# A change to a kernel

A Trainium2 kernel in raw Bass. Each change is traced through the code before it is run; then its result is given, and at the end why.

## The inputs

From the reference program:

~~~python
D_MODEL = 1024
BATCH = 1
SEQ = 128
DEPTH = 2
DEC_BATCH = 1
DEC_SEQ = 128
PAST_LEN = 128
GRID_W = 64
N_EVEN = (DEPTH + 1) // 2
N_ODD = DEPTH // 2
A_W = D_MODEL // 2
DH_A = 64
H_A = A_W // DH_A
NA_KH = 8
NA_KW = 16
QCB = 16
KCB = 32
NCB = GRID_W // QCB
B_W = D_MODEL // 2
DK = 128
DV = 128
H_B = B_W // DK
CONV_K = 3
CHUNK = 64
MIX_W = A_W + B_W
IN_COLS = 3 * A_W + 4 * B_W + 4 * H_B
POOL_WINDOWS = (2, 4, 8, 16)
POOL_G = D_MODEL // len(POOL_WINDOWS)
D_FF = 7 * D_MODEL // 2
N_EXP = 8
TOP_K = 2
EPS = 1e-6
NEG_INF = -1e30
kernel_name = 'hybrid_diffusion_prefix_step'
_drawn_inputs = setup_inputs
def setup_inputs(seed: int = 0) -> dict:
    key = jax.random.key(seed)
    keys = iter(jax.random.split(key, 40))
    def nrm(shape, scale):
        return jax.random.normal(next(keys), shape, jnp.float32) * scale
    d = D_MODEL
    dt = jnp.exp(jax.random.uniform(next(keys), (N_EVEN, 2, H_B), jnp.float32, math.log(1e-3), math.log(1e-1)))
    a_log = jnp.log(jax.random.uniform(next(keys), (N_EVEN, 2, H_B), jnp.float32, 1.0, 16.0))
    return {
        'x_prompt': nrm((BATCH, SEQ, d), 1.0),
        'x_sample': nrm((DEC_BATCH, DEC_SEQ, d), 1.0),
        'cache_k_ctx': nrm((DEC_BATCH, N_EVEN, PAST_LEN, H_A, DH_A), 1.0),
        'cache_v_ctx': nrm((DEC_BATCH, N_EVEN, PAST_LEN, H_A, DH_A), 1.0),
        'state_delta': nrm((DEC_BATCH, N_EVEN, 2, H_B, DK, DV), 0.1),
        'c': nrm((DEC_BATCH, d), 1.0),
        'c_ctx': nrm((d,), 1.0),
        'w_mod': nrm((DEPTH, d, 6 * d), 0.5 * d ** -0.5),
        'b_mod': nrm((DEPTH, 6 * d), 0.02),
        'norm_g': 1.0 + nrm((DEPTH, 2, d), 0.1),
        'final_g': 1.0 + nrm((d,), 0.1),
        'w_in': nrm((N_EVEN, d, IN_COLS), d ** -0.5),
        'conv_w': nrm((N_EVEN, CONV_K, 3 * B_W), CONV_K ** -0.5),
        'a_log': a_log,
        'dt_bias': dt + jnp.log(-jnp.expm1(-dt)),
        'rpb': nrm((N_EVEN, H_A, 2 * NA_KH - 1, 2 * NA_KW - 1), 0.1),
        'o_gain': 1.0 + nrm((N_EVEN, DV), 0.1),
        'w_out': nrm((N_EVEN, MIX_W, d), MIX_W ** -0.5),
        'ffn_gate': nrm((N_EVEN, d, D_FF), d ** -0.5),
        'ffn_up': nrm((N_EVEN, d, D_FF), d ** -0.5),
        'ffn_down': nrm((N_EVEN, D_FF, d), D_FF ** -0.5),
        'pool_w': nrm((N_ODD, len(POOL_WINDOWS), POOL_G, POOL_G), POOL_G ** -0.5),
        'pool_scale': 1.0 + nrm((N_ODD, d), 0.1),
        'w_router': nrm((N_ODD, d, N_EXP), d ** -0.5),
        'moe_gate': nrm((N_ODD, N_EXP, d, D_FF), d ** -0.5),
        'moe_up': nrm((N_ODD, N_EXP, d, D_FF), d ** -0.5),
        'moe_down': nrm((N_ODD, N_EXP, D_FF, d), D_FF ** -0.5),
    }
def setup_inputs(seed=0):
    import zlib
    import numpy as np
    out = dict(_drawn_inputs(seed))
    spreads = {}
    factors = {'rpb': 32.299, 'o_gain': 3.639, 'cache_k_ctx': 3.035}
    for name, (base, spread) in spreads.items():
        noise = np.random.default_rng([zlib.crc32(name.encode()), seed]).standard_normal(out[name].shape)
        drawn = base * np.exp(spread * noise) if base else spread * noise
        out[name] = __import__('jax').numpy.asarray(drawn.astype(out[name].dtype))
    for name, factor in factors.items():
        out[name] = (out[name] * factor).astype(out[name].dtype)
    return out
~~~

## The kernel

This version passes the check below. Parts that the changes do not touch are left out, as marked.

~~~python
from contextlib import ExitStack
import concourse.bass as bass
from concourse import mybir
F32 = mybir.dt.float32
R32 = mybir.dt.float32r
I32 = mybir.dt.int32
U32 = mybir.dt.uint32
BF16 = mybir.dt.bfloat16
ALU = mybir.AluOpType
ACT = mybir.ActivationFunctionType
AX = mybir.AxisListType
P = 128
D = 1024
KT = D // P
NB = 2
H_A, DH_A, A_W = 8, 64, 512
H_B, DK, B_W = 4, 128, 512
GRID_W = 64
# ... lines 19 to 23 left out
N_EXP = 8
# ... lines 25 to 28 left out
RAW = 6
SPLIT = 3
LEVELS = 7
MOD_FIRST = 4
MOD_WIN = 6
MOD_FFN = MOD_FIRST + MOD_WIN
WIN = 2 * MOD_FIRST
WOUT = WIN + 14 + 2 * MOD_WIN
FFN = WOUT + 4
FFN_CHUNK = 6 + 4
MOE = FFN + 4 + 4 + FFN_CHUNK * (NC - 1) + 2
UNROLL = 3
UNITS_E = 6 * NC
assert MOD_FFN + 2 * NC == 24 and (NC - 1) % UNROLL == 0
assert FFN_CHUNK * UNROLL % RAW == 0 and MOE % RAW == 0 and UNITS_E % RAW == 0
WIN_ORDER = (("b", 3), ("b", 4), ("b", 5), ("aq", 0), ("ak", 1), ("av", 2), ("z", 6))
SEMS = """LT_saved L_beta L_masked L_turned ab_saved ab_turned acc_added acc_zeroed act_step attnT_saved
attn_masked attn_turned band_ready band_scaled beta_ready bias_loaded bias_masked cache_loaded
cols_saved consts_ready conv_done conv_mid conv_sum counts_turned csil_ready csplit_ready ct_ready
decay_ready diag_ready diff_ready dve_step egc_ready finalg_loaded g_ready gates_saved gates_turned
# ... lines 49 to 57 stand in the diff
weights_used x1_tmp x_loaded x_updated xg_hi xg_lo xn_ready xn_turned xx_saved xx_turned yT_hi
yT_lo y_hi y_lo y_ready y_stored y_turned yb_ready yp_ready yss_ready ystd_ready z_gained zr_ready""".split()
def win_unit(i, h=0):
# ... lines 61 to 63 left out
def ffn_unit(u):
    return FFN + 8 + FFN_CHUNK * u
def rep(ap, axis, n):
    shape = list(ap.shape)
    shape.insert(axis, n)
    return ap.unsqueeze(axis).broadcast_to(shape)
def build(nc, x_prompt, x_sample, cache_k, cache_v, state0, c, c_ctx, w_mod, b_mod, norm_g, final_g,
# ... lines 71 to 74 left out
    with top:
# ... lines 76 to 78 left out
        raw_full = [top.enter_context(nc.semaphore(f"raw_full{i}")) for i in range(RAW)]
        ps = top.enter_context(nc.psum_tensor("ps", [P, 8, 512], F32))
# ... lines 81 to 84 left out
        ident = sbuf(top, "ident", [P])
        ones = sbuf(top, "ones", [P])
        eps = sbuf(top, "eps", [1])
# ... lines 88 to 105 left out
        tri = sbuf(mixer, "tri", [4, P])
        lev = sbuf(mixer, "lev", [LEVELS, 2, P], BF16)
        b_ch = sbuf(mixer, "b_ch", [12, 256])
        R = sbuf(mixer, "R", [16, P])
# ... lines 110 to 114 left out
        bias = sbuf(mixer, "bias", [H_A, P])
# ... lines 116 to 122 left out
        sm = sbuf(mixer, "sm", [24, 16])
# ... lines 124 to 135 left out
        T = [sbuf(work, f"T{i}", [16, P]) for i in range(7)]
        work.close()
        decay, attn, LT, CTa, X, XT, M1 = T
# ... lines 139 to 141 left out
        diag = sbuf(tail, "diag", [4, 4, P])
# ... lines 143 to 175 left out
        finalg = diag[:, 0:2].rearrange("p a k n -> p (a k n)")
# ... lines 177 to 179 left out
        def load(sp, n, k, src, first=False):
            if not first:
                sp.wait_ge(s["lo_ready"], n - RAW + 1)
            sp.dma_start(raw[:, k % RAW], src).then_inc(raw_full[k % RAW], 16)
        def split_hi(act, n, k, turn):
            act.wait_ge(raw_full[k % RAW], 16 * turn)
            act.wait_ge(s["weights_used"], n + 1)
            nc.scalar.activation(w_hi[:, k % SPLIT], raw[:, k % RAW], ACT.Copy).then_inc(s["hi_ready"], 1)
        def split_lo(dve, n, k):
            dve.wait_ge(s["hi_ready"], n + 1)
            nc.vector.tensor_tensor(w_lo[:, k % SPLIT], raw[:, k % RAW], w_hi[:, k % SPLIT].bitcast(F32),
                                    ALU.subtract).then_inc(s["lo_ready"], 1)
# ... lines 192 to 195 left out
        def multiply(pe, n, k, xh, xl, kt0, banks, start, stop):
            pe.wait_ge(s["lo_ready"], n + 1)
            for i, (b, bank) in enumerate(banks):
                cut = slice(b * P, b * P + P)
# ... lines 200 to 277 left out
        def _(pool):
            steps = [0]
            def step(ins):
                steps[0] += 1
                ins.then_inc(s["pool_step"], 1)
                pool.wait_ge(s["pool_step"], steps[0])
# ... lines 284 to 290 left out
            nc.gpsimd.tensor_tensor(fold[:, :], ident[:, 0:2], ident[:, 2:4], ALU.add).then_inc(s["consts_ready"], 1)
# ... lines 292 to 296 left out
            pool.sem_inc(s["tri_ready"], 1)
            step(nc.gpsimd.memset(rev[:, :], 0.0))
            for r in range(NROW):
                cut = slice(r * GRID_W, (r + 1) * GRID_W)
                keep(rev[cut, cut], [[1, GRID_W]], 1 - GRID_W, 1, fill=1.0, op=ALU.not_equal)
            step(nc.gpsimd.memset(lev[:, :, :, :], 0.0))
            for l in range(LEVELS):
                h = 1 << l
                v = lev[:, l].rearrange("p d (b r) -> p d b r", r=2 * h)
# ... lines 306 to 313 left out
            for r in range(NROW):
                v = bias[r * GRID_W:(r + 1) * GRID_W].rearrange("p h (r c) -> p (h r) c", r=NROW)
# ... lines 316 to 319 left out
            pool.wait_ge(s["g_ready"], 1)
            pool.wait_ge(s["mod_cols_saved"], MOD_FFN)
            nc.gpsimd.tensor_copy(attn[:, :, :], rep(sm[:, 8], 2, P)).then_inc(s["grep_ready"], 1)
# ... lines 323 to 350 stand in the diff
                    nc.gpsimd.tensor_tensor(ct[:, 8 * b:8 * b + 8].rearrange("p (d h) n -> p d h n", d=2),
                                            LT[:, 8 * b:8 * b + 8].rearrange("p (d h) n -> p d h n", d=2),
                                            rep(lev[:, l], 2, H_B), ALU.mult).then_inc(s["ct_ready"], 1)
            pool.wait_ge(s["m1_turned"], 20)
            pool.wait_ge(s["kdf_ready"], 1)
            pool.wait_ge(s["ktok_saved"], 1)
            for d in range(2):
                nc.gpsimd.tensor_tensor(CTa[:, 4 * d:4 * d + 4], b_ch[:, 8:10].rearrange("p a (c n) -> p (a c) n", n=P),
                                        rep(sm[:, 13, 4 * d:4 * d + 4], 2, P), ALU.mult).then_inc(s["kd_ready"], 1)
# ... lines 360 to 362 left out
            def gates(i):
                pool.wait_ge(s["mod_cols_saved"], (MOD_FFN, MOD_FFN + 1, MOD_FFN + NC, MOD_FFN + NC)[i])
                if i == 2:
                    pool.wait_ge(s["pgate_ready"], 1)
                gate = pgate if i == 2 else mcol[:, i // 2, 24 * (i % 2) + 16:24 * (i % 2) + 24]
                if i:
                    pool.wait_ge(s["gates_turned"], i)
                for b in range(NB):
                    for h in range(2):
                        nc.gpsimd.tensor_tensor(diag[:, 2 * b + h], rep(ident[:, :], 1, 4),
                                                rep(gate[:, 4 * h:4 * h + 4, b], 2, P), ALU.mult)\
                            .then_inc(s["diag_ready"], 1)
# ... lines 375 to 393 left out
        def _(act):
            steps = [0]
            def step(ins):
                steps[0] += 1
                ins.then_inc(s["act_step"], 1)
                act.wait_ge(s["act_step"], steps[0])
            def fetch(dst, src, name):
                act.dma_start(dst, src).then_inc(s[name], 16)
# ... lines 402 to 419 left out
            def copy_row(n, m, j, bank):
                act.wait_ge(s["weights_used"], used(n))
                nc.scalar.activation(m[0:4, j], ps[0:4, bank, :], ACT.Copy).then_inc(s["mod_rows_copied"], 1)
            def norm(i):
# ... lines 424 to 432 left out
                nc.scalar.activation(std[:, :], var[:, :], ACT.Sqrt).then_inc(s["std_ready"], 1)
            def modulate(m, i, hTf, hTh=None):
                for b in range(NB):
                    act.wait_ge(s["xn_turned"], 2 * m + b + 1)
                    for t in range(4, KT):
                        last = nc.scalar.activation(hTf[:, t, b * P:b * P + P], ps[:, 4 + 2 * b + t // 4, (t % 4) * P:(t % 4 + 1) * P],
                                                    ACT.Identity, scale=scp[:, i, t, b:b + 1],
                                                    bias=mcol[:, i // 2, 24 * (i % 2) + t, b:b + 1])
# ... lines 441 to 456 left out
            def copy_proj(i):
# ... lines 458 to 468 left out
                nc.scalar.activation(out, src, ACT.Copy, scale=scale).then_inc(s["proj_saved"], 1)
# ... lines 470 to 487 left out
            nc.scalar.activation(sm[:, 4], sm[:, 3], ACT.Ln, bias=1.0).then_inc(s["softplus_l"], 1)
            def conv_tmp(t):
                return (LT if t < 8 else CTa)[:, 2 * (t % 8):2 * (t % 8) + 2]
            act.wait_ge(s["mod_cols_saved"], MOD_FFN)
            for t in range(12):
                nc.scalar.activation(conv_tmp(t), b_ch[:, t], ACT.Identity, scale=conv_cols[:, 1, t:t + 1])\
                    .then_inc(s["conv_mid"], 1)
            act.wait_ge(s["k_turned"], 1)
            nc.scalar.activation(kcT[:, :, :], ps[:, 4].rearrange("p (a n) -> p a n", n=P), ACT.Copy).then_inc(s["k_saved"], 1)
            nc.scalar.activation(kc[:, :], ps[:, 5], ACT.Copy).then_inc(s["k_saved"], 1)
# ... lines 498 to 500 left out
            for j in range(3):
                act.wait_ge(s["conv_sum"], 12 + 4 * j + 4)
                nc.scalar.activation(b_ch[:, 4 * j:4 * j + 4], (LT[:, 8 * j:8 * j + 8] if j < 2 else CTa[:, 0:8])
# ... lines 504 to 507 left out
            nc.scalar.activation(R.rearrange("p (a c) n -> p a (c n)", c=2), b_ch[:, 0:8], ACT.Square).then_inc(s["sq_ready"], 1)
            act.wait_ge(s["gc_saved"], 1)
            nc.scalar.activation(sm[:, 12], sm[:, 10], ACT.Exp).then_inc(s["egc_ready"], 1)
# ... lines 511 to 516 stand in the diff
            for b in range(NB):
                act.wait_ge(s["diff_ready"], b + 1)
                nc.scalar.activation(decay[:, 8 * b:8 * b + 8], decay[:, 8 * b:8 * b + 8], ACT.Exp, scale=-1.0)\
                    .then_inc(s["decay_ready"], 1)
            for i in range(3):
# ... lines 522 to 536 stand in the diff
                    nc.scalar.activation(M1[:, 4 * g:4 * g + 4].rearrange("p a n -> p (a n)"), ps[:, g], ACT.Copy)\
                        .then_inc(s["m1_saved"], 1)
            for g in range(4):
                act.wait_ge(s["vnew_turned"], g + 1)
                nc.scalar.activation(M1[:, 4 * g:4 * g + 4].rearrange("p a n -> p (a n)"), ps[:, g], ACT.Copy)\
                    .then_inc(s["vnew_saved"], 1)
            act.wait_ge(s["o_b_turned"], 2)
            nc.scalar.activation(y[:, 0, 512:1024], ps[:, 4], ACT.Copy).then_inc(s["ob0_ready"], 1)
            act.wait_ge(s["state_turned"], 1)
            nc.scalar.activation(CTa[:, 8:16].rearrange("p (a c) n -> p a (c n)", c=4), ps[:, 0:2, :], ACT.Copy)\
# ... lines 547 to 550 left out
            nc.scalar.activation(sm[:, 16, 0:8], sm[:, 15, 0:8], ACT.Sqrt).then_inc(s["ystd_ready"], 1)
            def save_gate(i):
                act.wait_ge(s["gates_turned"], i + 1)
                if i:
                    act.wait_ge(s["x_updated"], i)
                nc.scalar.activation(gate_bc.rearrange("p b (h n) -> p (b h) n", n=512), ps[:, 0:4, :], ACT.Copy)\
                    .then_inc(s["gates_saved"], 1)
            act.wait_ge(s["y_turned"], 2)
            act.wait_ge(s["state_stored"], 48)
# ... lines 560 to 566 stand in the diff
            modulate(1, 1, hTf1, hTh1)
            def ffn_split(n, k, turn, count):
                for i in range(count):
                    split_hi(act, n + i, k + i, turn + (k + i) // RAW + 1)
# ... lines 571 to 574 left out
            def ffn_boundary(n, k, turn, c):
                ffn_split(n, k, turn, 3)
                for b in range(NB):
                    act.wait_ge(s["h_turned"], NB * c + b + 1)
                    nc.scalar.activation(hcTh[:, :, b * P:b * P + P], ps[:, 2 * b, :].rearrange("p (t n) -> p t n", n=P),
# ... lines 580 to 586 stand in the diff
                for u in range(UNROLL):
                    k = ffn_unit(u)
                    n = k + FFN_CHUNK * UNROLL * r
                    turn = FFN_CHUNK * UNROLL // RAW * r
                    ffn_split(n, k, turn, 2)
                    copy_row(n - 1, m41, 1, 1)
                    ffn_split(n + 2, k + 2, turn, 2)
                    ffn_silu(n + 1)
                    ffn_split(n + 4, k + 4, turn, 2)
                    ffn_boundary(n + 6, k + 6, turn, UNROLL * r + u + 1)
            ffn_split(MOE - 2, MOE - 2, 0, 2)
            copy_row(MOE - 3, m41, 1, 1)
            save_gate(1)
            norm(2)
            fetch(poolw[:, :, :], pool_w[0].rearrange("g (t p) n -> p (g t) n", p=P), "poolw_loaded")
            save_gate(2)
# ... lines 603 to 609 stand in the diff
                nc.scalar.activation(htok_h[:, b], ps[:, 4 + 2 * b:6 + 2 * b, :], ACT.Copy).then_inc(s["htok_hi"], 1)
            act.wait_ge(s["route_dd"], 1)
            nc.scalar.activation(rt[:, 5, :, 1:2], rt[:, 5, :, 0:1], ACT.Exp).then_inc(s["route_exp"], 1)
            def save_gathered(q, cnt):
                act.wait_ge(s["gathered_hi"], cnt)
                nc.scalar.activation(hTh1[:, :, q * P:q * P + P].rearrange("p (a c) n -> p a c n", c=4),
                                     ps[:, 6:8, :].rearrange("p a (c n) -> p a c n", n=P), ACT.Copy).then_inc(s["xg_hi"], 1)
            def save_result(n_last):
                act.wait_ge(s["weights_used"], used(n_last))
                nc.scalar.activation(yh.rearrange("p (a n) -> p a n", n=512), ps[:, 2:4, :], ACT.Copy).then_inc(s["y_hi"], 1)
            def expert(n0, turn0, hbase, q, j):
                def save_hidden(cnt):
                    act.wait_ge(s["h_turned"], cnt + 1)
                    nc.scalar.activation(hcTh[:, :, 0:P], ps[:, 4, :].rearrange("p (t n) -> p t n", n=P), ACT.Copy)\
# ... lines 624 to 627 left out
                def chunk(cc, peeled):
                    m = n0 + 6 * cc - 2
                    for k in range(6):
# ... lines 631 to 634 left out
                        split_hi(act, m + k, 4 + k, turn0 + cc + (4 + k) // RAW)
                        if k == 3:
                            gate_silu(m + 1)
                for k in range(4):
                    split_hi(act, n0 + k, k, turn0 + 1)
# ... lines 640 to 645 left out
                    chunk(cc, 0)
                split_hi(act, n0 + UNITS_E - 2, 4, turn0 + NC)
                save_hidden(hbase + NC - 1)
# ... lines 649 to 654 stand in the diff
                with act.Fori(0, N_EXP // 2) as e2:
                    for q in range(2):
                        j = p * N_EXP + e2 * 2 + q
                        expert(MOE + UNITS_E * j, MOE // RAW + NC * j, NB * NC + NC * j, q, j)
# ... lines 659 to 661 left out
        def _(dve):
            steps = [0]
            VT = nc.vector.tensor_tensor
            def step(ins):
                steps[0] += 1
                ins.then_inc(s["dve_step"], 1)
                dve.wait_ge(s["dve_step"], steps[0])
# ... lines 669 to 681 left out
            def save_cols(count, bank, f, chunks=1):
                dve.wait_ge(s["mod_cols_turned"], count + 1)
                VT(mcol_all[:, bass.ds(4 * f, 4 * chunks), :],
                   ps[:, bank, 0:8 * chunks].rearrange("p (k b) -> p k b", b=NB),
                   rep(flat(bcol)[:, bass.ds(4 * f, 4 * chunks)], 2, NB), ALU.add).then_inc(s["mod_cols_saved"], 1)
            def scales(i, saved):
                dve.wait_ge(s["mod_cols_saved"], saved)
# ... lines 689 to 744 left out
            nc.vector.scalar_tensor_tensor(col(8).rearrange("p (b n) -> p b n", b=NB), col(7).rearrange("p (b n) -> p b n", b=NB),
                                           -1.0, rep(sm[:, 5, 0:8], 1, NB), ALU.mult, ALU.mult).then_inc(s["g_ready"], 1)
# ... lines 747 to 762 left out
            for b in range(NB):
                dve.wait_ge(s["gcrow_turned"], b + 1)
                for d in range(2):
                    cut = slice(8 * b + 4 * d, 8 * b + 4 * d + 4)
                    last = VT(decay[:, cut], ps[:, 6 + d].rearrange("p (h n) -> p h n", n=P),
                              rep(sm[:, 10, cut], 2, P), ALU.subtract)
                step(last)
                nc.vector.tensor_scalar(decay[:, 8 * b:8 * b + 8], decay[:, 8 * b:8 * b + 8], 0.0, None, ALU.max)\
                    .then_inc(s["diff_ready"], 1)
            PR = (X[:, 0:8], X[:, 8:16], XT[:, 0:8])
            mx = sm[:, 18:21].rearrange("p a (c n) -> p (a c) n", n=8)
            den = sm[:, 21:23].rearrange("p a (c n) -> p (a c) n", n=8)
            dve.wait_ge(s["bias_masked"], 1)
            for i in range(3):
                dve.wait_ge(s["scores_turned"], i + 1)
                nc.vector.tensor_reduce(mx[:, i], ps[:, 2 * i:2 * i + 2, :].rearrange("p a (c n) -> p (a c) n", n=P),
                                        AX.X, ALU.max).then_inc(s["mx_ready"], 1)
            dve.wait_ge(s["mx_ready"], 3)
            step(VT(mx[:, 3], mx[:, 1], mx[:, 2], ALU.max))
# ... lines 782 to 793 stand in the diff
                    last = VT(y[:, b, 0:512].rearrange("p (a r n) -> p a r n", r=2, n=DH_A)[:, :, par],
# ... lines 795 to 811 stand in the diff
            dve.wait_ge(s["egc_ready"], 1)
            for d in range(2):
                last = VT(R[:, 8 + 4 * d:12 + 4 * d], bank(6 + d), rep(sm[:, 12, 8 + 4 * d:12 + 4 * d], 2, P), ALU.mult)
            step(last)
            for d in range(2):
# ... lines 817 to 835 stand in the diff
                VT(XT[:, cut], rep(ident[:, :], 1, 4), XT[:, cut], ALU.subtract).then_inc(s["xx_saved"], 1)
            with dve.Fori(0, LEVELS - 1) as l:
                dve.wait_ge(s["xx_saved"], 4 * l + 4)
                for g in range(4):
                    cut = slice(4 * g, 4 * g + 4)
# ... lines 841 to 846 stand in the diff
            step(last)
            yb1 = y[:, 1, 512:1024].rearrange("p (h n) -> p h n", n=P)
            step(VT(yb1, bank(5), R[:, 0:4], ALU.add))
            step(VT(yb1, yb1, R[:, 4:8], ALU.add))
            dve.wait_ge(s["ob0_ready"], 1)
            for b in range(NB):
                yb = y[:, b, 512:1024].rearrange("p (h n) -> p h n", n=P)
                last = VT(R[:, 8 + 4 * b:12 + 4 * b], yb, yb, ALU.mult)
            step(last)
            step(nc.vector.tensor_reduce(sm[:, 14, 0:8], R[:, 8:16], AX.X, ALU.add))
            nc.vector.tensor_scalar(sm[:, 15, 0:8], sm[:, 14, 0:8], 1.0 / DK, EPS, ALU.mult, ALU.add).then_inc(s["yss_ready"], 1)
            dve.wait_ge(s["ystd_ready"], 1)
            dve.wait_ge(s["z_gained"], 1)
            step(nc.vector.reciprocal(sm[:, 17, 0:8], sm[:, 16, 0:8]))
            for b in range(NB):
                yb = y[:, b, 512:1024].rearrange("p (h n) -> p h n", n=P)
                last = VT(yb, yb, rep(sm[:, 17, 4 * b:4 * b + 4], 2, P), ALU.mult)
            step(last)
            VT(y[:, :, 512:1024], y[:, :, 512:1024], z[:, :, :], ALU.mult).then_inc(s["yb_ready"], 1)
            for b in range(NB):
# ... lines 867 to 873 stand in the diff
            def update(i, n_last):
                dve.wait_ge(s["gates_saved"], i + 1)
                if n_last is not None:
# ... lines 877 to 884 left out
            update(0, FFN - 1)
            norm(1)
            modulate(1, 1, hTf1, hTh1, hTl1)
            def ffn_lo(n, k, count):
                for i in range(count):
                    split_lo(dve, n + i, k + i)
# ... lines 891 to 895 left out
            def ffn_boundary(n, k, c, first=False):
                ffn_lo(n, k, 2)
                if not first:
                    save_cols(MOD_FFN + c - 1, 1, MOD_FFN + 2 * (c - 1), 2)
                for b in range(NB):
                    dve.wait_ge(s["hc_hi"], NB * c + b + 1)
# ... lines 902 to 908 stand in the diff
                for u in range(UNROLL):
                    k = ffn_unit(u)
                    n = k + FFN_CHUNK * UNROLL * r
                    ffn_lo(n, k, 6)
                    ffn_hidden(n + 3, UNROLL * r + u + 1)
                    ffn_boundary(n + 6, k + 6, UNROLL * r + u + 1)
            ffn_lo(MOE - 2, MOE - 2, 2)
# ... lines 916 to 919 left out
            VT(pgate[:, :, :], mcol[:, 1, 16:24], rep(pscale_cols, 2, NB), ALU.mult).then_inc(s["pgate_ready"], 1)
            dve.wait_ge(s["counts_turned"], 1)
            step(nc.vector.reciprocal(tmp[:, 0], ps[:, 3]))
            step(VT(flat(band), flat(band), tmp[:, 0], ALU.mult))
            VT(band[:, :, :], band[:, :, :], rep(ident[:, :], 1, 4), ALU.subtract).then_inc(s["band_scaled"], 1)
            norm(2)
            for b in range(NB):
                dve.wait_ge(s["pooled"], b + 1)
                VT(hTf1[:, :, b * P:b * P + P], ps[:, 2 * b:2 * b + 2, :].rearrange("p a (c n) -> p (a c) n", n=P),
                   rep(scp[:, 2, :, b], 2, P), ALU.mult).then_inc(s["yp_ready"], 1)
# ... lines 930 to 933 left out
            dve.wait_ge(s["logits_turned"], 1)
# ... lines 935 to 947 left out
            dve.sem_inc(s["mask_ready"], 1)
# ... lines 949 to 956 left out
            dve.wait_ge(s["pos_turned"], 1)
            step(nc.vector.scalar_tensor_tensor(rt[:, 11].rearrange("p b e -> p (b e)"), ps[:, 1, 0:16], 1.0,
                                                rt[:, 7].rearrange("p b e -> p (b e)"), ALU.add, ALU.mult))
            for q in range(NB):
                cut = slice(N_EXP * q, N_EXP * q + N_EXP)
# ... lines 962 to 1039 left out
            dve.wait_ge(s["gates_saved"], 4)
# ... lines 1041 to 1045 left out
            dve.wait_ge(s["finalg_loaded"], 16)
# ... lines 1047 to 1050 left out
        def _(pe):
            MM = nc.tensor.matmul
            def turn(out, src, n=P):
                return nc.tensor.transpose(out, src, ident[0:n, 0:n])
            pe.sem_inc(s["weights_used"], SPLIT)
            pe.wait_ge(s["consts_ready"], 1)
            pe.wait_ge(s["rows_loaded"], 96)
            turn(ps[:, 7, 0:92], rowsA[0:92, :], 92).then_inc(s["rows_turned"], 1)
            turn(ps[:, 6, 128:224], rowsB[0:96, :], 96).then_inc(s["rows_turned"], 1)
# ... lines 1060 to 1067 left out
            def mod_cols(m, slots, bank):
# ... lines 1069 to 1072 left out
                last.then_inc(s["mod_cols_turned"], 1)
# ... lines 1074 to 1080 left out
            for f in range(MOD_FIRST + 1):
                if f < MOD_FIRST:
                    if f == 3:
                        pe.wait_ge(s["mod_rows_copied"], 1)
                    mod_product(mod_unit(f), mod_unit(f), csp, f % 3)
                if f:
                    pe.wait_ge(s["mod_rows_copied"], f)
                    if f >= 2:
                        pe.wait_ge(s["mod_cols_saved"], f - 1)
# ... lines 1090 to 1097 left out
            for i, (kind, _) in enumerate(WIN_ORDER):
# ... lines 1099 to 1101 left out
                if i >= 2:
                    pe.wait_ge(s["proj_saved"], i - 1)
# ... lines 1104 to 1123 left out
                if i:
                    pe.wait_ge(s["mod_rows_copied"], f)
                if i < MOD_WIN:
                    mod_product(mod_unit(f), mod_unit(f), csp, 2)
                if i:
                    pe.wait_ge(s["mod_cols_saved"], f - 1)
                    mod_cols(m4, [(f - 1) % 3], 3)
            pe.wait_ge(s["proj_saved"], 7)
            pe.wait_ge(s["mod_cols_saved"], MOD_FFN)
# ... lines 1133 to 1139 left out
            pe.wait_ge(s["tri_ready"], 1)
# ... lines 1141 to 1144 left out
            MM(ps[:, 6, 16:32], ones[:, :], sm[:, 8], start=True, stop=True).then_inc(s["gc_turned"], 1)
            def scores(q_blk, kT, k0, bank0, biased):
                if biased:
                    for par in range(2):
                        MM(ps[:, bank0 + par, :], rev[:, :], bias.rearrange("p (a r) n -> p r a n", r=2)[:, par], start=True, stop=False)
                for a in range(4):
                    for par in range(2):
                        rowsl = slice(64 * par, 64 * par + 64)
# ... lines 1153 to 1162 left out
            for b in range(NB):
                if b:
                    pe.wait_ge(s["diff_ready"], b)
# ... lines 1166 to 1171 stand in the diff
            for i in range(3):
# ... lines 1173 to 1179 stand in the diff
                    cut = slice(h * DH_A, h * DH_A + DH_A)
                    last = MM(ps[:, b, cut], PT[b][:, at], vA[:, b, cut], start=True, stop=b == 0)
# ... lines 1182 to 1200 stand in the diff
            last.then_inc(s["v_turned"], 1)
            for h in range(H_B):
                last = turn(ps[:, 6, h * P:h * P + P], tile(1, h, 0))
            last.then_inc(s["ktok_turned"], 1)
            pe.wait_ge(s["ktok_saved"], 1)
            for d in range(2):
# ... lines 1207 to 1220 stand in the diff
                for half in range(2):
                    l = 2 * r + half
                    ct = (CTa, decay)[half]
                    def m1(g):
# ... lines 1225 to 1227 left out
                        for i in range(4 * g, 4 * g + 4):
                            last = MM(ps[:, g, (i % 4) * P:(i % 4 + 1) * P], ct[:, i], X[:, i], start=True, stop=True)
                        last.then_inc(s["m1_turned"], 1)
                    def xx(g):
                        pe.wait_ge(s["m1_saved"], 4 * l + g + 1)
                        pe.wait_ge(s["xx_saved"], 4 * l + g + 3)
                        for i in range(4 * g, 4 * g + 4):
                            cut = slice((i % 4) * P, (i % 4 + 1) * P)
                            MM(ps[:, 4 + 2 * (g % 2), cut], XT[:, i], M1[:, i], start=True, stop=True)
                            last = MM(ps[:, 5 + 2 * (g % 2), cut], M1[:, i], XT[:, i], start=True, stop=True)
# ... lines 1238 to 1261 left out
            last.then_inc(s["qs_turned"], 1)
# ... lines 1263 to 1276 left out
            def gates(i):
                for q in range(4):
                    pe.wait_ge(s["diag_ready"], 4 * i + q + 1)
                    last = MM(ps[:, q, :], ones[:, :], diag[:, q].rearrange("p a n -> p (a n)"), start=True, stop=True)
                last.then_inc(s["gates_turned"], 1)
# ... lines 1282 to 1284 left out
            pe.wait_ge(s["gates_saved"], 1)
# ... lines 1286 to 1294 left out
            def ffn_boundary(n, k, c, first=False):
# ... lines 1296 to 1303 left out
                if not first:
                    pe.wait_ge(s["mod_cols_saved"], MOD_FFN + c)
# ... lines 1306 to 1312 left out
            with pe.Fori(0, (NC - 1) // UNROLL) as r:
                for u in range(UNROLL):
# ... lines 1315 to 1319 left out
                    pe.wait_ge(s["mod_rows_copied"], MOD_FFN + 2 * c)
# ... lines 1321 to 1323 left out
            pe.wait_ge(s["mod_rows_copied"], 24)
            pe.wait_ge(s["hc_lo"], NB * NC)
            gates(1)
            ffn_down_proj(MOE - 2, MOE - 2, stop=True)
            pe.wait_ge(s["gates_saved"], 2)
            mod_cols(m41, (0, 1), 1)
            pe.wait_ge(s["band_ready"], 1)
            MM(ps[:, 3, :], ones[:, :], flat(band), start=True, stop=True).then_inc(s["counts_turned"], 1)
            pe.wait_ge(s["band_scaled"], 1)
            for b in range(NB):
# ... lines 1334 to 1337 left out
                last.then_inc(s["pooled"], 1)
            pe.wait_ge(s["poolw_loaded"], 16)
# ... lines 1340 to 1342 left out
                    for t in range(2):
                        last = MM(ps[:, 4 + 2 * b + g // 2, (g % 2) * 256:(g % 2 + 1) * 256], hTf1[:, 2 * g + t, b * P:b * P + P],
                                  poolw[:, 2 * g + t, :], start=t == 0, stop=t == 1)
# ... lines 1346 to 1355 stand in the diff
                    last = MM(ps[:, 0, 8 * b:8 * b + 8], hTf1[:, t, b * P:b * P + P], w_rt[:, t, :], start=t == 0, stop=t == KT - 1)
            last.then_inc(s["logits_turned"], 1)
            for b in range(NB):
                for t in range(KT):
                    last = turn(ps[:, 4 + 2 * b + t // 4, (t % 4) * P:(t % 4 + 1) * P], hTf1[:, t, b * P:b * P + P])
                last.then_inc(s["htok_turned"], 1)
            pe.wait_ge(s["mask_ready"], 1)
            MM(ps[:, 1, 0:8], sup[:, :], rt[:, 7, 0], start=True, stop=True)
            MM(ps[:, 1, 8:16], ones[:, :], rt[:, 7, 0], start=True, stop=False)
            MM(ps[:, 1, 8:16], sup[:, :], rt[:, 7, 1], start=False, stop=True)
            MM(ps[:, 1, 16:24], ones[:, :], rt[:, 7, 0], start=True, stop=False)
            MM(ps[:, 1, 16:24], ones[:, :], rt[:, 7, 1], start=False, stop=True).then_inc(s["pos_turned"], 1)
            def gather_hi(cnt):
                pe.wait_ge(s["st_ready"], cnt)
                for b in range(NB):
                    turn(ps[:, 5, b * P:b * P + P], ST[:, b].bitcast(F32))
# ... lines 1372 to 1383 left out
            def expert(n0, hbase, q, j):
# ... lines 1385 to 1423 left out
                    down_proj(m + 4, 8)
                    turn_hidden(hbase + cc)
                pe.wait_ge(s["hc_lo"], hbase + NC)
# ... lines 1427 to 1436 stand in the diff
            with pe.Fori(0, passes) as p:
                with pe.Fori(0, N_EXP // 2) as e2:
                    for q in range(2):
# ... lines 1440 to 1445 left out
_INS = ["x_prompt", "x_sample", "cache_k_ctx", "cache_v_ctx", "state_delta", "c", "c_ctx", "w_mod", "b_mod", "norm_g",
        "final_g", "w_in", "conv_w", "a_log", "dt_bias", "rpb", "o_gain", "w_out", "ffn_gate", "ffn_up", "ffn_down",
# ... lines 1448 to 1465 left out
~~~

## The check

Each version is built for the chip and then run in the instruction-level simulator with its race detector on. The run must end, and the outputs must be finite and agree with the reference within bounds. A version can fail by a data race, a semaphore race, a deadlock, NaN or inf, wrong values, a read of memory that it has not written, or a refusal by the build. The simulator fills memory that was never written with NaN and refuses most reads of bytes that still belong to an earlier tile.

## Change 1, to the kernel above

~~~diff
--- before.py
+++ after.py
@@ -49,9 +49,9 @@
 gathered_hi gathered_lo gc_saved gc_turned gcrow_turned grep_ready hT_by_scalar
 hT_by_vector h_hi_ready h_lo_ready h_ready h_turned hc_hi hc_lo hi_ready htok_hi htok_lo
 htok_turned k_saved k_turned kd_ready kdf_ready kn_ready ks_turned ktok_saved ktok_turned lo_ready
-logits_turned m1_saved m1_turned mask_ready mod_cols_saved mod_cols_turned mod_rows_copied mx_ready
+len_diag len_inverse len_turned logits_turned m1_saved m1_turned mask_ready mod_cols_saved mod_cols_turned mod_rows_copied mx_ready
 npass_ready o_b_turned o_turned oa_ready ob0_ready pT_saved p_exp p_in p_turned pgate_ready pool_mixed
-pool_step pooled poolw_loaded pos_turned proj_saved qn_ready qs_turned result_zeroed rhs_ready
+pool_step pooled poolw_loaded pos_turned proj_saved qk_turned qn_ready qs_turned result_zeroed rhs_ready
 route_dd route_exp rows_loaded rows_turned rq_ready s_saved scattered scores_turned scp_ready
 silu_ready silu_z small_loaded soft_in softplus_l sq_ready ss_turned st_ready state_saved
 state_stored state_turned std_ready sumsq_ready tri_ready v_turned var_ready vnew_saved vnew_turned
@@ -323,28 +323,20 @@
             pool.wait_ge(s["silu_z"], 1)
             nc.gpsimd.tensor_tensor(z.rearrange("p b (h v) -> p (b h) v", v=DK), z.rearrange("p b (h v) -> p (b h) v", v=DK),
                                     rep(ogain[:, :], 1, 8), ALU.mult).then_inc(s["z_gained"], 1)
+            pool.wait_ge(s["len_inverse"], 1)
+            nc.gpsimd.tensor_tensor(LT[:, 0:8], rep(ident[:, :], 1, 8), rep(sm[:, 17, 0:8], 2, P), ALU.mult)\
+                .then_inc(s["len_diag"], 1)
             for b in range(NB):
                 pool.wait_ge(s["L_beta"], b + 1)
-                for t, m, name in ((decay, 2, "L_masked"), (attn, 0, "attn_masked")):
-                    v = t[:, 8 * b:8 * b + 8].rearrange("p (d h) n -> p d h n", d=2)
-                    nc.gpsimd.tensor_tensor(v, v, rep(tri[:, m:m + 2], 2, H_B), ALU.mult).then_inc(s[name], 1)
-            pool.wait_ge(s["oa_ready"], 2)
-            for g in range(4):
-                cut = slice(4 * g, 4 * g + 4)
-                if g % 2 == 0:
-                    pool.wait_ge(s["L_masked"], g // 2 + 1)
-                nc.gpsimd.tensor_tensor(X[:, cut], decay[:, cut], rep(lev[:, 0, 1 - g % 2], 1, 4), ALU.mult)\
-                    .then_inc(s["x1_tmp"], 1)
-            pool.wait_ge(s["LT_saved"], 1)
-            for g in range(4):
-                cut = slice(4 * g, 4 * g + 4)
-                nc.gpsimd.tensor_tensor(XT[:, cut], LT[:, cut], rep(lev[:, 0, g % 2], 1, 4), ALU.mult)\
-                    .then_inc(s["x1_tmp"], 1)
+                v = attn[:, 8 * b:8 * b + 8].rearrange("p (d h) n -> p d h n", d=2)
+                nc.gpsimd.tensor_tensor(v, v, rep(tri[:, 0:2], 2, H_B), ALU.mult).then_inc(s["attn_masked"], 1)
             for l in range(1, LEVELS):
                 ct = (CTa, decay)[(l - 1) % 2]
+                if l == 1:
+                    pool.wait_ge(s["LT_saved"], 1)
                 if l == 2:
                     pool.wait_ge(s["L_turned"], 1)
-                    pool.wait_ge(s["x1_tmp"], 8)
+                    pool.wait_ge(s["x1_tmp"], 1)
                 if l >= 3:
                     pool.wait_ge(s["m1_turned"], 4 * (l - 2))
                 for b in range(NB):
@@ -511,6 +503,8 @@
             nc.scalar.activation(sm[:, 13], sm[:, 11], ACT.Exp).then_inc(s["kdf_ready"], 1)
             PR = (X[:, 0:8], X[:, 8:16], XT[:, 0:8])
             PT = (M1[:, 0:8], M1[:, 8:16], XT[:, 8:16])
+            act.wait_ge(s["ss_turned"], 1)
+            nc.scalar.activation(sm[:, 16], ps[:, 6, 0:16], ACT.Sqrt, bias=eps[:, 0:1]).then_inc(s["rq_ready"], 1)
             for i in range(3):
                 act.wait_ge(s["p_in"], i + 1)
                 nc.scalar.activation(PR[i], PR[i], ACT.Exp).then_inc(s["p_exp"], 1)
@@ -522,15 +516,14 @@
                 act.wait_ge(s["p_turned"], i + 1)
                 nc.scalar.activation(PT[i].rearrange("p (a c) n -> p a (c n)", c=4), ps[:, 2 * i:2 * i + 2, :], ACT.Copy)\
                     .then_inc(s["pT_saved"], 1)
-            act.wait_ge(s["ss_turned"], 1)
-            nc.scalar.activation(LT.rearrange("p (a c) n -> p a (c n)", c=4), ps[:, 4:8, :], ACT.Sqrt, bias=eps[:, 0:1])\
-                .then_inc(s["rq_ready"], 1)
+            for n in range(WOUT, WOUT + SPLIT):
+                split_hi(act, n, n, n // RAW + 1)
             act.wait_ge(s["ktok_turned"], 1)
             nc.scalar.activation(b_ch[:, 8:10], ps[:, 6].rearrange("p (a n) -> p a n", a=2), ACT.Copy).then_inc(s["ktok_saved"], 1)
             act.wait_ge(s["L_turned"], 1)
-            nc.scalar.activation(LT.rearrange("p (a c) n -> p a (c n)", c=4), ps[:, 4:8, :], ACT.Copy).then_inc(s["LT_saved"], 1)
+            nc.scalar.activation(LT.rearrange("p (a c) n -> p a (c n)", c=4), ps[:, 0:4, :], ACT.Copy).then_inc(s["LT_saved"], 1)
             act.wait_ge(s["attn_turned"], 1)
-            nc.scalar.activation(attn.rearrange("p (a c) n -> p a (c n)", c=4), ps[:, 0:4, :], ACT.Copy).then_inc(s["attnT_saved"], 1)
+            nc.scalar.activation(attn.rearrange("p (a c) n -> p a (c n)", c=4), ps[:, 4:8, :], ACT.Copy).then_inc(s["attnT_saved"], 1)
             with act.Fori(0, LEVELS - 1) as l:
                 for g in range(4):
                     act.wait_ge(s["m1_turned"], 4 * l + g + 1)
@@ -560,7 +553,7 @@
             for b in range(NB):
                 nc.scalar.activation(hTh1[:, :, b * P:b * P + P], ps[:, 2 * b:2 * b + 2, :].rearrange("p a (c n) -> p (a c) n", n=P),
                                      ACT.Copy).then_inc(s["yT_hi"], 1)
-            for n in range(WOUT, FFN):
+            for n in range(WOUT + SPLIT, FFN + 2):
                 split_hi(act, n, n, n // RAW + 1)
             save_gate(0)
             norm(1)
@@ -580,7 +573,7 @@
                                          ACT.Copy).then_inc(s["hc_hi"], 1)
                 ffn_split(n + 3, k + 3, turn, 1)
                 copy_row(n + 1, m41, 0, 3)
-            ffn_split(FFN, FFN, 0, 4)
+            ffn_split(FFN + 2, FFN + 2, 0, 2)
             ffn_silu(FFN + 1)
             ffn_boundary(FFN + 4, FFN + 4, 0, 0)
             with act.Fori(0, (NC - 1) // UNROLL) as r:
@@ -603,7 +596,6 @@
             norm(3)
             fetch(w_rt[:, :, :], w_router[0].rearrange("(t p) e -> p t e", p=P), "poolw_loaded")
             modulate(2, 3, hTf1)
-            save_gate(3)
             fetch(finalg, final_g.partition_broadcast(P), "finalg_loaded")
             for b in range(NB):
                 act.wait_ge(s["htok_turned"], b + 1)
@@ -649,6 +641,7 @@
                 split_hi(act, n0 + UNITS_E - 1, 5, turn0 + NC)
             act.wait_ge(s["npass_ready"], 1)
             passes = nc.scalar.value_load(npass[0:1, 0:1], min_val=1, max_val=2)
+            save_gate(3)
             save_gathered(0, 1)
             act.wait_ge(s["result_zeroed"], 1)
             with act.Fori(0, passes) as p:
@@ -782,12 +775,22 @@
             for i in range(3):
                 VT(PR[i], ps[:, 2 * i:2 * i + 2, :].rearrange("p a (c n) -> p (a c) n", n=P),
                    rep(mx[:, 0 if i == 0 else 3], 2, P), ALU.subtract).then_inc(s["p_in"], 1)
+            dve.wait_ge(s["rq_ready"], 1)
+            nc.vector.reciprocal(sm[:, 17], sm[:, 16]).then_inc(s["len_inverse"], 1)
+            dve.wait_ge(s["len_inverse"], 1)
+            VT(LT[:, 8:16], rep(ident[:, :], 1, 8), rep(sm[:, 17, 8:16], 2, P), ALU.mult).then_inc(s["len_diag"], 1)
             for i in range(3):
                 dve.wait_ge(s["p_exp"], i + 1)
                 last = nc.vector.tensor_reduce(den[:, i], PR[i], AX.X, ALU.add)
             step(last)
             step(VT(den[:, 1], den[:, 1], den[:, 2], ALU.add))
             step(nc.vector.reciprocal(den[:, 0:2], den[:, 0:2]))
+            dve.wait_ge(s["len_turned"], 1)
+            qv = b_ch[:, 0:4].rearrange("p a (c n) -> p (a c) n", n=P)
+            kv = b_ch[:, 4:8].rearrange("p a (c n) -> p (a c) n", n=P)
+            inv = ps[:, 4:8, :].rearrange("p a (c n) -> p (a c) n", n=P)
+            VT(kv, kv, inv[:, 8:16], ALU.mult).then_inc(s["kn_ready"], 1)
+            nc.vector.scalar_tensor_tensor(qv, qv, DK ** -0.5, inv[:, 0:8], ALU.mult, ALU.mult).then_inc(s["qn_ready"], 1)
             for b in range(NB):
                 dve.wait_ge(s["o_turned"], b + 1)
                 for par in range(2):
@@ -795,17 +798,35 @@
                               ps[:, b].rearrange("p (a r n) -> p a r n", r=2, n=DH_A)[:, :, par],
                               rep(den[:, b, 4 * par:4 * par + 4], 2, DH_A), ALU.mult)
                 last.then_inc(s["oa_ready"], 1)
-            dve.wait_ge(s["rq_ready"], 1)
-            step(nc.vector.reciprocal(LT[:, :, :], LT[:, :, :]))
-            qv = b_ch[:, 0:4].rearrange("p a (c n) -> p (a c) n", n=P)
-            kv = b_ch[:, 4:8].rearrange("p a (c n) -> p (a c) n", n=P)
-            nc.vector.scalar_tensor_tensor(qv, qv, DK ** -0.5, LT[:, 0:8], ALU.mult, ALU.mult).then_inc(s["qn_ready"], 1)
-            VT(kv, kv, LT[:, 8:16], ALU.mult).then_inc(s["kn_ready"], 1)
+            def bank(i):
+                return ps[:, i].rearrange("p (h n) -> p h n", n=P)
+            for n in range(WOUT, WOUT + 2):
+                split_lo(dve, n, n)
+            for b in range(NB):
+                dve.wait_ge(s["qk_turned"], b + 1)
+                dve.wait_ge(s["decay_ready"], b + 1)
+                for d in range(2):
+                    cut = slice(8 * b + 4 * d, 8 * b + 4 * d + 4)
+                    last = VT(attn[:, cut], bank(2 + b), decay[:, cut], ALU.mult)
+                step(last)
+                for d in range(2):
+                    cut = slice(8 * b + 4 * d, 8 * b + 4 * d + 4)
+                    last = VT(decay[:, cut], bank(b), decay[:, cut], ALU.mult)
+                step(last)
+                VT(decay[:, 8 * b:8 * b + 8], decay[:, 8 * b:8 * b + 8], rep(sm[:, 9, 8 * b:8 * b + 8], 2, P), ALU.mult)\
+                    .then_inc(s["L_beta"], 1)
+                dve.wait_ge(s["L_beta"], b + 1)
+                dve.wait_ge(s["tri_ready"], 1)
+                v = decay[:, 8 * b:8 * b + 8].rearrange("p (d h) n -> p d h n", d=2)
+                VT(v, v, rep(tri[:, 2:4], 2, H_B), ALU.mult).then_inc(s["L_masked"], 1)
+            dve.wait_ge(s["L_masked"], 2)
+            for g in range(4):
+                cut = slice(4 * g, 4 * g + 4)
+                last = VT(X[:, cut], decay[:, cut], rep(lev[:, 0, 1 - g % 2], 1, 4), ALU.mult)
+            last.then_inc(s["x1_tmp"], 1)
             dve.wait_ge(s["v_turned"], 1)
             dve.wait_ge(s["beta_ready"], 1)
             dve.wait_ge(s["gc_saved"], 1)
-            def bank(i):
-                return ps[:, i].rearrange("p (h n) -> p h n", n=P)
             for d in range(2):
                 VT(R[:, 4 * d:4 * d + 4], bank(4), rep(sm[:, 9, 4 * d:4 * d + 4], 2, P), ALU.mult)
             dve.wait_ge(s["ks_turned"], 1)
@@ -817,19 +838,11 @@
                 last = VT(R[:, 8 + 4 * d:12 + 4 * d], bank(5), R[:, 8 + 4 * d:12 + 4 * d], ALU.subtract)
             step(last)
             VT(R[:, 8:16], R[:, 8:16], rep(sm[:, 9, 8:16], 2, P), ALU.mult).then_inc(s["rhs_ready"], 1)
-            for b in range(NB):
-                dve.wait_ge(s["decay_ready"], b + 1)
-                for d in range(2):
-                    cut = slice(8 * b + 4 * d, 8 * b + 4 * d + 4)
-                    last = VT(attn[:, cut], bank(2 + b), decay[:, cut], ALU.mult)
-                step(last)
-                for d in range(2):
-                    cut = slice(8 * b + 4 * d, 8 * b + 4 * d + 4)
-                    last = VT(decay[:, cut], bank(b), decay[:, cut], ALU.mult)
-                step(last)
-                VT(decay[:, 8 * b:8 * b + 8], decay[:, 8 * b:8 * b + 8], rep(sm[:, 9, 8 * b:8 * b + 8], 2, P), ALU.mult)\
-                    .then_inc(s["L_beta"], 1)
-            dve.wait_ge(s["x1_tmp"], 8)
+            dve.wait_ge(s["LT_saved"], 1)
+            for g in range(4):
+                cut = slice(4 * g, 4 * g + 4)
+                last = VT(XT[:, cut], LT[:, cut], rep(lev[:, 0, g % 2], 1, 4), ALU.mult)
+            step(last)
             for g in range(4):
                 cut = slice(4 * g, 4 * g + 4)
                 VT(X[:, cut], rep(ident[:, :], 1, 4), X[:, cut], ALU.subtract)
@@ -841,6 +854,7 @@
                     dve.wait_ge(s["xx_turned"], 4 * l + g + 1)
                     VT(X[:, cut], X[:, cut], bank(4 + 2 * (g % 2)), ALU.subtract)
                     VT(XT[:, cut], XT[:, cut], bank(5 + 2 * (g % 2)), ALU.subtract).then_inc(s["xx_saved"], 1)
+            split_lo(dve, WOUT + 2, WOUT + 2)
             dve.wait_ge(s["qs_turned"], 1)
             for d in range(2):
                 last = VT(R[:, 4 * d:4 * d + 4], bank(6 + d), rep(sm[:, 12, 8 + 4 * d:12 + 4 * d], 2, P), ALU.mult)
@@ -867,7 +881,7 @@
                 dve.wait_ge(s["yT_hi"], b + 1)
                 VT(hTl1[:, :, b * P:b * P + P], ps[:, 2 * b:2 * b + 2, :].rearrange("p a (c n) -> p (a c) n", n=P),
                    hTh1[:, :, b * P:b * P + P].bitcast(F32), ALU.subtract).then_inc(s["yT_lo"], 1)
-            for n in range(WOUT, FFN):
+            for n in range(WOUT + SPLIT, FFN + 2):
                 split_lo(dve, n, n)
             step(nc.vector.memset(csp1.bitcast(F32), 0.0))
             split_conditions(csp1)
@@ -902,7 +916,7 @@
                     VT(hcTl[:, :, b * P:b * P + P], ps[:, 2 * b, :].rearrange("p (t n) -> p t n", n=P),
                        hcTh[:, :, b * P:b * P + P].bitcast(F32), ALU.subtract).then_inc(s["hc_lo"], 1)
                 ffn_lo(n + 2, k + 2, 2)
-            ffn_lo(FFN, FFN, 4)
+            ffn_lo(FFN + 2, FFN + 2, 2)
             ffn_hidden(FFN + 3, 0)
             ffn_boundary(FFN + 4, FFN + 4, 0, first=True)
             with dve.Fori(0, (NC - 1) // UNROLL) as r:
@@ -1166,6 +1180,11 @@
                 for i in range(8):
                     last = MM(ps[:, 6 + i // 4, (i % 4) * P:(i % 4 + 1) * P], attn[:, 8 * b + i], tri[:, 1 - i // 4], start=True, stop=True)
                 last.then_inc(s["gcrow_turned"], 1)
+            pe.wait_ge(s["sq_ready"], 1)
+            pe.wait_ge(s["diff_ready"], 2)
+            for i in range(16):
+                last = MM(ps[:, 6, i:i + 1], R[:, i], ones[:, 0:1], start=True, stop=True)
+            last.then_inc(s["ss_turned"], 1)
             PR = (X[:, 0:8], X[:, 8:16], XT[:, 0:8])
             PT = (M1[:, 0:8], M1[:, 8:16], XT[:, 8:16])
             pe.wait_ge(s["p_exp"], 3)
@@ -1173,7 +1192,13 @@
                 for h in range(8):
                     last = turn(ps[:, 2 * i + h // 4, (h % 4) * P:(h % 4 + 1) * P], PR[i][:, h])
                 last.then_inc(s["p_turned"], 1)
-            pe.wait_ge(s["pT_saved"], 3)
+            pe.wait_ge(s["len_diag"], 2)
+            for i in range(4):
+                if i == 2:
+                    pe.wait_ge(s["pT_saved"], 3)
+                last = MM(ps[:, 4 + (i + 2) % 4, :], ones[:, :], LT[:, 4 * ((i + 2) % 4):4 * ((i + 2) % 4) + 4].rearrange("p a n -> p (a n)"),
+                          start=True, stop=True)
+            last.then_inc(s["len_turned"], 1)
             for b in range(NB):
                 for h in range(H_A):
                     at = 4 * (h % 2) + h // 2
@@ -1182,19 +1207,16 @@
                     if b:
                         last = MM(ps[:, b, cut], PT[2][:, at], vc[:, cut], start=False, stop=True)
                 last.then_inc(s["o_turned"], 1)
-            pe.wait_ge(s["sq_ready"], 1)
-            pe.wait_ge(s["diff_ready"], 2)
-            for i in range(4):
-                last = MM(ps[:, 4 + i, :], ones[:, :], R[:, 4 * i:4 * i + 4].rearrange("p a n -> p (a n)"), start=True, stop=True)
-            last.then_inc(s["ss_turned"], 1)
             def tile(i, h, b):
                 return b_ch[:, 4 * i + h, b * P:b * P + P]
             pe.wait_ge(s["kn_ready"], 1)
+            pe.wait_ge(s["qn_ready"], 1)
             pe.wait_ge(s["oa_ready"], 2)
             for b in range(NB):
                 for h in range(H_B):
                     MM(ps[:, b, h * P:h * P + P], tile(1, h, b), tile(1, h, b), start=True, stop=True)
-                    MM(ps[:, 2 + b, h * P:h * P + P], tile(0, h, b), tile(1, h, b), start=True, stop=True)
+                    last = MM(ps[:, 2 + b, h * P:h * P + P], tile(0, h, b), tile(1, h, b), start=True, stop=True)
+                last.then_inc(s["qk_turned"], 1)
             for b in range(NB):
                 for h in range(H_B):
                     last = turn(ps[:, 4 + b, h * P:h * P + P], tile(2, h, b))
@@ -1207,14 +1229,14 @@
                 for h in range(H_B):
                     last = MM(ps[:, 6 + d, h * P:h * P + P], tile(1, h, 1), s0[:, d, h], start=True, stop=True)
             last.then_inc(s["ks_turned"], 1)
-            pe.wait_ge(s["rhs_ready"], 1)
             pe.wait_ge(s["L_masked"], 2)
             for i in range(16):
-                last = turn(ps[:, 4 + i // 4, (i % 4) * P:(i % 4 + 1) * P], decay[:, i])
+                last = turn(ps[:, i // 4, (i % 4) * P:(i % 4 + 1) * P], decay[:, i])
             last.then_inc(s["L_turned"], 1)
             pe.wait_ge(s["attn_masked"], 2)
+            pe.wait_ge(s["rhs_ready"], 1)
             for i in range(16):
-                last = turn(ps[:, i // 4, (i % 4) * P:(i % 4 + 1) * P], attn[:, i])
+                last = turn(ps[:, 4 + i // 4, (i % 4) * P:(i % 4 + 1) * P], attn[:, i])
             last.then_inc(s["attn_turned"], 1)
             pe.wait_ge(s["attnT_saved"], 1)
             with pe.Fori(0, (LEVELS - 1) // 2) as r:
@@ -1346,10 +1368,9 @@
             last.then_inc(s["pool_mixed"], 1)
             gates(2)
             turn_xn(2, 3, xn1)
-            gates(3)
             pe.wait_ge(s["hT_by_vector"], 6)
             pe.wait_ge(s["hT_by_scalar"], 6)
-            pe.wait_ge(s["gates_saved"], 4)
+            pe.wait_ge(s["gates_saved"], 3)
             pe.wait_ge(s["poolw_loaded"], 32)
             for b in range(NB):
                 for t in range(KT):
@@ -1427,10 +1448,12 @@
                 down_proj(n0 + UNITS_E - 2, 4, stop=True)
             pe.wait_ge(s["npass_ready"], 1)
             passes = nc.tensor.value_load(npass[0:1, 0:1], min_val=1, max_val=2)
+            gates(3)
             pe.wait_ge(s["htok_lo"], 2)
             gather_hi(1)
             pe.wait_ge(s["xg_hi"], 1)
             gather_part(htok_l, "gathered_lo")
+            pe.wait_ge(s["gates_saved"], 4)
             for k in range(2):
                 last = MM(ps[:, 2 + k, :], zr[:, 0:P], zr[:, P:P + 512], start=True, stop=True)
             last.then_inc(s["result_zeroed"], 1)
~~~

### Trace

1. The diff, hunk by hunk.
 - SEMS: adds `len_diag`, `len_inverse`, `len_turned`, `qk_turned`.
 - Pool: builds `LT[:, 0:8]` as diagonals and masks only `attn`. The `X` and `XT` products leave Pool. The wait `x1_tmp` goes from 8 to 1, and `LT_saved` is waited on at l == 1.
 - ScalarE mixer: `Sqrt` of `ps[:, 6, 0:16]` into `sm[:, 16]` runs early. `split_hi` for WOUT..WOUT+2 runs early. `LT` is saved from banks 0-3 and `attn` from banks 4-7.
 - ScalarE later: units up to FFN+1 are split before `save_gate(0)`. `save_gate(3)` moves from before `fetch(finalg, ...)` to after the `npass_ready` wait.
 - VectorE: reciprocal into `sm[:, 17]`, diagonals in `LT[:, 8:16]`, q/k scaling from banks 4-7, decay/attn products, L mask, `X` and `XT`, and the shifted `split_lo` calls.
 - PE: 16 one-column sums in bank 6, four broadcasts in banks 4-7, `qk_turned`, L transposes to banks 0-3, attn transposes to banks 4-7. `gates(3)` moves behind `npass_ready`, and the router wait is now `gates_saved` 3.

2. Length values. `R[:, i]` holds squares for head tile i//2, batch i%2. `MM(ps[:, 6, i:i + 1], R[:, i], ones[:, 0:1])` sums over channels and leaves token n on partition n. The diagonal of `sm[:, 17]` times ones puts 1/len(n) in column n of every partition. Bank 4+j holds `LT[4j:4j+4]`, so `inv[:, 0:8]` is q and `inv[:, 8:16]` is k, matching `qv` and `kv`. The order i=0..3 gives banks 6, 7, 4, 5, and both instructions have one PSUM tensor input. The values agree with the old formula.

3. Is bank 6 free for the sums, and are banks 4-7 free for the broadcasts? The sums wait `diff_ready` 2, after VectorE has read banks 6 and 7. The broadcast into 6 waits `len_diag` 2, which follows `len_inverse` and `rq_ready`, so the ScalarE read is over. Banks 4 and 5 wait `pT_saved` 3. In `LT`, the conv scratch was consumed before `sq_ready`, which leads to `ss_turned`. No overlap arises.

4. Products. PE waits `kn_ready`, `qn_ready` and `oa_ready` 2, then writes banks 0/2 for b=0 and increments `qk_turned` to 1; banks 1/3 bring it to 2. VectorE waits b+1 before reading banks 2+b and b. While PE writes 1 and 3, VectorE reads only 2 and 0. Old values in banks 2 and 3 were released by `pT_saved` 3.

5. Does VectorE read `lev` before Pool has written it? `tri_ready` is incremented before the `lev` code, so it proves nothing about `lev`. VectorE has, however, passed `len_turned`, which needs Pool's `len_diag`, issued after the `lev` writes, and it has passed `bias_masked`. Whether the final `lev` writes use `step` is in lines 306 to 313, left out. The printed `memset` does use it.

6. In-place masking. `L_beta` reaches b+1 and VectorE waits on it before masking `decay`. Pool waits on the same value before masking `attn[8b:8b+8]`, written before it and closed by `step(last)`. For `X`, VectorE waits `L_masked` 2. Pool overwrites `decay` at l=2 only after `L_turned` and `x1_tmp` 1, the one increment following all four products. `XT` waits `LT_saved`; its old reader finished at `o_turned` 2.

7. Swapped banks. L transposes into 0-3 need `L_masked` 2, after VectorE read all four. attn transposes into 4-7 need `rhs_ready`, after VectorE read 4-7. ScalarE reads 0-3 for `LT_saved`, then 4-7 for `attnT_saved`, and PE waits `attnT_saved` before the first m1 bank. `rhs_ready` needs `ks_turned`, which PE increments earlier, so no cycle forms.

8. Splits. WOUT = 8+14+12 = 34 and FFN = 38. `split_hi` of 34, 35, 36 waits `weights_used` 35, 36, 37; the initial 3 plus 34 used units give 37. The later loop covers 37, 38, 39 at turn 7, the same as `0 + 38 // 6 + 1`. The following `ffn_split(FFN + 2, ..., 2)` covers 40 and 41. Each index is split once on both engines. Unit 39 needs unit 36 used before `save_gate(0)`. PE's WOUT loop is left out, as is the load queue's order, so neither can be settled here.

9. The moved gate. What else lives in the bytes of `diag`? `finalg = diag[:, 0:2].rearrange("p a k n -> p (a k n)")`: 2·4·128 = 1024 columns, exactly q = 0 and q = 1 of the gate diagonals.

10. Before the change, ScalarE ran `save_gate(3)`, whose `act.wait_ge(s["gates_turned"], i + 1)` waits for 4, and only then `fetch(finalg, ...)`. That wait proved PE had finished reading all of `diag` in `gates(3)`, and through `diag_ready` that Pool had finished writing it. The removed line carried this wait.

11. After the change the ScalarE order is `modulate(2, 3, hTf1)`, `fetch(finalg, ...)`, the `htok_turned` copies, the `route_dd` exponent, `npass_ready`, `save_gate(3)`. `fetch` itself is only `act.dma_start(dst, src).then_inc(...)`, with no wait. The highest `gates_turned` ScalarE has seen is 3, from `save_gate(2)`.

12. Pool's i=3 pass starts at `gates_turned` 3 and writes `diag[:, 0]` to `diag[:, 3]`. Nothing orders the writes to slots 0 and 1 with the DMA, issued once `xn_turned` allows the modulate.

13. Could PE's read still precede the DMA? PE's `gates(3)` now stands after `pe.wait_ge(s["npass_ready"], 1)`, after the logits, the `htok_turned` transposes and the position matmuls. PE reads `diag[:, 0]` and `diag[:, 1]` there with only `diag_ready` 13 to 16 as wait. `poolw_loaded` concerns other DMAs, and `finalg_loaded` is awaited only by VectorE near the end. The DMA write and these PE reads are therefore unordered, and PE's read is normally the later one. The gate product may sum final_g values, or Pool may overwrite finalg.

14. Does the late `gates(3)` deadlock? Pool needs `gates_turned` 3, which `gates(2)` gives. ScalarE's `save_gate(3)` needs `gates_turned` 4 and `x_updated` 3 and stands before `save_gathered(0, 1)`. PE issues `gates(3)` before waiting `xg_hi`. No cycle appears.

15. Ranking. The mixer rewrite closes on its printed waits, with a small hidden risk in the load order. The lost ordering between the `finalg` DMA and both the Pool writes and the PE reads of `diag[:, 0:2]` is present on every schedule. Wrong gate values could follow, but the unordered access comes first. The forecast is a data race reported on `diag`.

Verdict before the run: it fails with a data race (chance of passing: 4 in 100).

### Result

The version failed with a data race.

~~~text
RaceCondition: Single-core race (core 0)
WRITE(diag) without proper synchronization with prior op WRITE(diag) which is Pool instruction #112, but this WRITE is only synchronized with Pool instructions through #111. The current op is SDMA packets on HWDGE queue of Activation (qActDynamicHW) engines 0,1,2,3,4,5,6,7,8,9,10,11,12,13,14,15 (#18 on engine 0).
Prior Instruction I-863 :  PL TensorTensor wait:S[gates_turned]>=3 out=[dt.float32@diag_set:[[2048, 128], [1, 512]]] in=[dt.float32@ident_set:[[128, 128], [0, 4], [1, 128]], dt.float32@mcol_set+176:[[192, 128], [2, 4], [0, 128]]] op=AluOpType.mult  update:S[diag_ready]++1
Current Instruction I-1505 : ACT DMACopy out=[dt.float32@diag_set:[[2048, 128], [1, 1024]]] in=[dt.float32@in_final_g_set:[[0, 128], [1, 1024]]] queue=qActDynamicHW mode=Copy oob_is_err=True cce_op=AluOpType.bypass single_packet=False ant_dge_precooked=True  update:S[finalg_loaded]+=16
~~~

## Trying a fix

Steps 9 to 13 found it. Pool #112, I-863, writes the gate diagonal after `gates_turned` 3; I-1505 loads `finalg` over slots 0 and 1, synchronized only through #111. A repair can put `fetch` behind `gates_turned` 4, which the moved `save_gate(3)` waits for.

~~~diff
--- before.py
+++ after.py
@@ -597,5 +597,4 @@
             fetch(w_rt[:, :, :], w_router[0].rearrange("(t p) e -> p t e", p=P), "poolw_loaded")
             modulate(2, 3, hTf1)
-            fetch(finalg, final_g.partition_broadcast(P), "finalg_loaded")
             for b in range(NB):
                 act.wait_ge(s["htok_turned"], b + 1)
@@ -643,4 +642,5 @@
             passes = nc.scalar.value_load(npass[0:1, 0:1], min_val=1, max_val=2)
             save_gate(3)
+            fetch(finalg, final_g.partition_broadcast(P), "finalg_loaded")
             save_gathered(0, 1)
             act.wait_ge(s["result_zeroed"], 1)
~~~

`gates_turned` 4 follows PE's last diagonal read, and PE waited for all 16 `diag_ready` increments, so Pool's writes and PE's reads both precede the DMA. The only printed reader waits for `finalg_loaded` 16 late, and the fetch adds no wait, so no cycle forms. The late gate may still clash with left-out uses of banks 0 to 3 or of `gate_bc`, which the first fault could have hidden. That leaves a modest risk. Chance of passing: 84 in 100.

The patched version passed the check.

The run confirms that the moved fetch passes the simulator; the patched version was not run on a chip. It cures the fault and gives up the load's overlap with routing; after the expert loops would also do. The forecast's "only printed reader" is false: `dve.wait_ge(s["finalg_loaded"], 16)` is a printed wait, while the lines behind it are left out. Its guess at left-out uses of banks 0 to 3 did not come true.

## Why change 1 failed

The rule comes from the alias in the code: a DMA into `finalg` needs a wait showing that `gates(3)` has finished with the diagonals. Before the change, `save_gate(3)` in front of the fetch carried that wait.

A chip would be harmed too. PE's `gates(3)` now follows routing, so the likely order is Pool write, DMA, PE read, and batch 0's gate becomes a column sum of final_g. If Pool writes last, `finalg` is damaged. Not run on a chip.

The trace in hindsight. The forecast was right. Steps 9 to 12 decided it, and they hold. Step 13 adds the PE reads, which the message does not name; the code bears it out.

Step 5 left the final `lev` writes to left-out lines, and step 8 left PE's WOUT loop and the load order there. The patched version keeps those parts and passes, so the check finds no fault in them. Step 14's finding of no cycle also fits that pass, since the patched version keeps the late `gates(3)`.

To carry over. When a wait-bearing call such as `save_gate(3)` is moved later on a queue, check each instruction it used to precede, above all a DMA into an alias of a buffer whose writers and readers that wait covered.
